# A change to a kernel

A Trainium2 kernel in Tile. Each change is traced through the code before it is run; then its result is given, and at the end why.

## The inputs

From the reference program:

~~~python
D_MODEL = 2048
BATCH = 1
SEQ = 256
DEPTH = 2
HEAD_DIM = 64
ATTN_BLOCK = 128
NORM_EPS = 1e-5
SWA_Q_HEADS = D_MODEL // 128
SWA_KV_HEADS = max(1, SWA_Q_HEADS // 8)
SWA_GROUP = SWA_Q_HEADS // SWA_KV_HEADS
SWA_WINDOW = 128
SWA_Q_W = SWA_Q_HEADS * HEAD_DIM
SWA_KV_W = SWA_KV_HEADS * HEAD_DIM
SSM_HEAD_DIM = 64
SSM_HEADS = D_MODEL // SSM_HEAD_DIM
SSM_D_INNER = SSM_HEADS * SSM_HEAD_DIM
SSM_GROUPS = 4
SSM_STATE = 128
SSM_BC_W = SSM_GROUPS * SSM_STATE
SSM_CONV = 4
SSM_CONV_DIM = SSM_D_INNER + 2 * SSM_BC_W
SSM_CHUNK = 128
DT_MIN = 1e-3
DT_MAX = 1e-1
AB_SPLITS = (SWA_Q_W,
             SWA_Q_W + SWA_KV_W,
             SWA_Q_W + 2 * SWA_KV_W,
             SWA_Q_W + 2 * SWA_KV_W + SSM_D_INNER,
             SWA_Q_W + 2 * SWA_KV_W + SSM_D_INNER + SSM_CONV_DIM)
AB_IN_W = AB_SPLITS[-1] + SSM_HEADS
AB_MIX_W = SWA_Q_W + SSM_D_INNER
DIL_HEADS = D_MODEL // HEAD_DIM
DIL_W = DIL_HEADS * HEAD_DIM
DIL_BRANCHES = ((128, 1), (512, 4), (2048, 16))
def setup_inputs(seed: int = 0) -> dict:
    key = jax.random.key(seed)
    ks = jax.random.split(key, 20)
    f32 = jnp.float32
    def dense(k, shape):
        return jax.random.normal(k, shape, f32) * (shape[-2] ** -0.5)
    def gain(k, shape):
        return 1.0 + 0.02 * jax.random.normal(k, shape, f32)
    dt = jnp.exp(jax.random.uniform(ks[11], (N_EVEN, SSM_HEADS), f32,
                                    math.log(DT_MIN), math.log(DT_MAX)))
    dt_bias = dt + jnp.log(-jnp.expm1(-dt))
    return {
        'x': jax.random.normal(ks[0], (BATCH, SEQ, D_MODEL), f32),
        'norm_mix': gain(ks[1], (DEPTH, D_MODEL)),
        'norm_ffn': gain(ks[2], (DEPTH, D_MODEL)),
        'w_up': dense(ks[3], (DEPTH, D_MODEL, D_FF)),
        'w_down': dense(ks[4], (DEPTH, D_FF, D_MODEL)),
        'ab_w_in': dense(ks[5], (N_EVEN, D_MODEL, AB_IN_W)),
        'ab_q_norm': gain(ks[6], (N_EVEN, HEAD_DIM)),
        'ab_k_norm': gain(ks[7], (N_EVEN, HEAD_DIM)),
        'ab_sinks': jax.random.normal(ks[8], (N_EVEN, SWA_Q_HEADS), f32),
        'ab_conv_w': jax.random.uniform(ks[9], (N_EVEN, SSM_CONV, SSM_CONV_DIM), f32, -0.5, 0.5),
        'ab_conv_b': jax.random.uniform(ks[10], (N_EVEN, SSM_CONV_DIM), f32, -0.1, 0.1),
        'ab_dt_bias': dt_bias,
        'ab_a_log': jnp.log(jax.random.uniform(ks[12], (N_EVEN, SSM_HEADS), f32, 1.0, 16.0)),
        'ab_d_skip': 1.0 + 0.1 * jax.random.normal(ks[13], (N_EVEN, SSM_HEADS), f32),
        'ab_gate_norm': gain(ks[14], (N_EVEN, SSM_D_INNER)),
        'ab_w_out': dense(ks[15], (N_EVEN, AB_MIX_W, D_MODEL)),
        'c_w_qkv': dense(ks[16], (N_ODD, D_MODEL, 3 * DIL_W)),
        'c_q_norm': gain(ks[17], (N_ODD, HEAD_DIM)),
        'c_k_norm': gain(ks[18], (N_ODD, HEAD_DIM)),
        'c_w_o': dense(ks[19], (N_ODD, DIL_W, D_MODEL)),
    }
def setup_inputs(seed=0):
    import zlib
    import numpy as np
    out = dict(_drawn_inputs(seed))
    spreads = {}
    factors = {'norm_ffn': 2.678,
     'ab_q_norm': 8.0,
     'ab_k_norm': 8.0,
     'ab_sinks': 122.522,
     'ab_gate_norm': 3.896,
     'c_q_norm': 99.486,
     'c_k_norm': 106.32}
    for name, (base, spread) in spreads.items():
        noise = np.random.default_rng([zlib.crc32(name.encode()), seed]).standard_normal(out[name].shape)
        drawn = base * np.exp(spread * noise) if base else spread * noise
        out[name] = jnp.asarray(drawn.astype(out[name].dtype))
    for name, factor in factors.items():
        out[name] = (out[name] * factor).astype(out[name].dtype)
    return out
~~~

## The kernel

This version passes the check below.

~~~python
from contextlib import ExitStack
import concourse.bass as bass
import concourse.tile as tile
from concourse import mybir
from concourse._compat import with_exitstack
F32 = mybir.dt.float32
F32R = mybir.dt.float32r
I32 = mybir.dt.int32
AF = mybir.ActivationFunctionType
OP = mybir.AluOpType
AX = mybir.AxisListType
D = 2048
T = 256
FF = 4 * D
EPS = 1e-5
NEG = -1e30
KD = D // 128
W = 512
KC = 2
NS = D // W
AQ, AK, AV, AZ, AX0, AB, AC, ADT = 0, 1024, 1152, 1280, 3328, 5376, 5888, 6400
R_MIX, R_FFN, R_GATE, R_CB, R_QK = 0, 32, 64, 80, 104
C_ID, C_TRI, C_CB, C_M0, C_M1, C_N1 = 0, 128, 256, 384, 768, 1152
C_ALL = 1536
R_ALL = 108
RAW = 4
AHEAD = 3
FREE = 1100.0
LIMIT = 1200.0
CAP = (2, 2, 2, 3)
XZ = ((0, 0), (1, 0), (0, 1), (2, 0), (1, 1), (3, 0), (2, 1), (3, 1))
@with_exitstack
def trunk(ctx: ExitStack, tc: tile.TileContext, x, norm_mix, norm_ffn, w_up, w_down, ab_w_in, ab_q_norm,
          ab_k_norm, ab_sinks, ab_conv_w, ab_conv_b, ab_dt_bias, ab_a_log, ab_d_skip, ab_gate_norm,
          ab_w_out, c_w_qkv, c_q_norm, c_k_norm, c_w_o, shapes, out):
    nc = tc.nc
    consts = ctx.enter_context(tc.tile_pool(name="consts", bufs=1))
    wpool = ctx.enter_context(tc.tile_pool(name="weights", bufs=4))
    slots = ctx.enter_context(tc.tile_pool(name="slots", bufs=18))
    work = ctx.enter_context(tc.tile_pool(name="work", bufs=11))
    small = ctx.enter_context(tc.tile_pool(name="small", bufs=4))
    accs = ctx.enter_context(tc.tile_pool(name="accs", bufs=4, space=bass.MemoryType.PSUM))
    auxs = ctx.enter_context(tc.tile_pool(name="auxs", bufs=4, space=bass.MemoryType.PSUM))
    dram = ctx.enter_context(tc.tile_pool(name="dram", bufs=1, space=bass.MemoryType.DRAM))
    ctx.enter_context(tc.manual_schedule())
    spent = {"V": 0.0, "S": 0.0, "PE": 0.0}
    class Engine:
        def __init__(self, engine, name, fixed, each):
            self.engine, self.name, self.fixed, self.each = engine, name, fixed, each
        def __getattr__(self, op):
            f = getattr(self.engine, op)
            def call(out, *a, **k):
                n = 1
                for d in out.shape[1:]:
                    n *= d
                spent[self.name] += self.fixed + n * self.each * (0.5 if op == "tensor_scalar" else 1)
                return f(out, *a, **k)
            return call
    V, S, PE = Engine(nc.vector, "V", 90, 1.04), Engine(nc.scalar, "S", 240, 0.83), Engine(nc.tensor, "PE", 0, 0.84)
    def slot(name):
        return slots.tile([128, 4, T], F32R, name=name, tag="slot")
    def w4(shape, name):
        return work.tile(shape, F32, name=name, tag="w4")
    def aux(name):
        return auxs.tile([128, W], F32, name=name, tag="aux")
    def f32(ap):
        return ap.bitcast(F32)
    nc.scalar.preload_act_table(AF.Exp)
    cst = consts.tile([128, C_ALL], F32, name="cst")
    par0 = w4([32, 128], "par0")
    nc.sync.dma_start(cst[:, :C_TRI], shapes[:, :C_TRI])
    nc.scalar.dma_start(par0, norm_mix.rearrange("l (k p) -> (l k) p", p=128))
    ident = cst[:, C_ID:C_ID + 128]
    res = consts.tile([128, 2, D], F32, name="res")
    xt = x.rearrange("b (t p) d -> p (b t) d", p=128)
    def load_x(j):
        nc.sync.dma_start(res[:, :, j * W:(j + 1) * W], xt[:, :, j * W:(j + 1) * W])
    gains = consts.tile([128, R_ALL], F32, name="gains")
    ones = consts.tile([128, 128], F32, name="ones")
    V.memset(ones, 1.0)
    pp = aux("pp")
    PE.transpose(pp[:, :32], par0, ident[:32, :32])
    V.tensor_copy(gains[:, :32], pp[:, :32])
    par = w4([108, 128], "par")
    nc.gpsimd.dma_start(par[R_FFN:R_GATE], norm_ffn.rearrange("l (k p) -> (l k) p", p=128))
    nc.gpsimd.dma_start(par[R_GATE:R_CB], ab_gate_norm.rearrange("l (k p) -> (l k) p", p=128))
    nc.gpsimd.dma_start(par[R_CB:R_QK], ab_conv_b.rearrange("l (k p) -> (l k) p", p=128))
    for i, g in enumerate((ab_q_norm, ab_k_norm, c_q_norm, c_k_norm)):
        for h in range(2):
            nc.gpsimd.dma_start(par[R_QK + i:R_QK + i + 1, h * 64:(h + 1) * 64], g)
    cw = w4([96, 128], "cw")
    nc.gpsimd.dma_start(cw, ab_conv_w.rearrange("l w (k p) -> (l w k) p", p=128))
    V.memset(par[0:32], 0.0)
    def rows(ap, n, name):
        t = consts.tile([128, n], F32, name=name)
        nc.gpsimd.dma_start(t, bass.AP(tensor=ap.tensor, offset=ap.offset, ap=[[0, 128], [1, n]]))
        return t
    dtb = rows(ab_dt_bias, 32, "dtb")
    alog = rows(ab_a_log, 32, "alog")
    dskip = rows(ab_d_skip, 32, "dskip")
    sinks = rows(ab_sinks, 16, "sinks")
    tri = cst[:, C_TRI:C_TRI + 128]
    cbm = cst[:, C_CB:C_CB + 128]
    mask0 = cst[:, C_M0:C_M0 + 384]
    mask1 = cst[:, C_M1:C_M1 + 384]
    mult1 = cst[:, C_N1:C_N1 + 384]
    cwT = consts.tile([128, 96], F32, name="cwT")
    def params():
        yield 16
        p = aux("pp")
        PE.transpose(p[:, :108], par, ident[:108, :108])
        PE.transpose(p[:, 128:224], cw, ident[:96, :96])
        V.tensor_copy(gains[:, R_FFN:], p[:, R_FFN:R_ALL])
        V.tensor_copy(cwT, p[:, 128:224])
        yield 4
    tasks = []
    done = set()
    clock = [0]
    def side(gen, label=None):
        tasks.append([clock[0], gen, label])
    def step(forced=False, skip=()):
        for t in tasks:
            if t not in skip and (forced or t[0] <= clock[0]):
                try:
                    d = next(t[1])
                    if d is None:
                        continue
                    t[0] = clock[0] + d
                except StopIteration:
                    tasks.remove(t)
                    if t[2] is not None:
                        done.add(t[2])
                return t
        return None
    load = {"V": 0.0, "S": 0.0}
    def tick():
        clock[0] += 1
        for e in load:
            load[e] = max(0.0, load[e] - FREE)
        ran = []
        while max(load.values()) < LIMIT and len(ran) < 4:
            before = dict(spent)
            t = step(skip=ran)
            if t is None:
                break
            ran.append(t)
            for e in load:
                load[e] += spent[e] - before[e] - 0.5 * (spent["PE"] - before["PE"])
    def need(label):
        while label not in done:
            assert step(True) or label in done, label
    def until(label):
        while label not in done:
            yield None
    def free(ps):
        done.add(id(ps))
    def rsqrt(v, scale, shape, name):
        a = small.tile(shape, F32, name=name + "a", tag="rs_a")
        y = small.tile(shape, F32, name=name + "y", tag="rs_y")
        t = small.tile(shape, F32, name=name + "t", tag="rs_t")
        V.tensor_scalar(a, v, scale, EPS, op0=OP.mult, op1=OP.add)
        V.tensor_scalar(t.bitcast(I32), a.bitcast(I32), 1, None, op0=OP.logical_shift_right)
        V.tensor_scalar(y.bitcast(I32), t.bitcast(I32), -1.0, float(0x5F3759DF), op0=OP.mult, op1=OP.add)
        for _ in range(3):
            V.tensor_tensor(t, y, y, op=OP.mult)
            V.scalar_tensor_tensor(t, t, -0.5, a, op0=OP.mult, op1=OP.mult)
            V.scalar_tensor_tensor(y, t, 1.5, y, op0=OP.add, op1=OP.mult)
        return y
    def split(hi, lo, src, gain=None):
        if gain is None:
            S.activation(hi, src, AF.Copy)
            V.tensor_tensor(lo, src, f32(hi), op=OP.subtract)
        else:
            S.activation(hi, src, AF.Copy, scale=gain)
            V.scalar_tensor_tensor(lo, src, gain, f32(hi), op0=OP.mult, op1=OP.subtract)
    units = []
    def unit(segs, ktiles, after, flip=False, needs={}):
        units.append((segs, ktiles, after, flip, needs))
    def run():
        todo = [(u, c) for u in units for c in range(0, len(u[1]), KC)]
        raws, parts = {}, {}
        def fetch(i):
            if i >= len(todo):
                return
            (segs, ktiles, *_), c = todo[i]
            kt = ktiles[c][0]
            raws[i] = raw = wpool.tile([128, KC, sum(s[2] for s in segs)], F32, name="wraw", bufs=RAW)
            o = 0
            for w, c0, m in segs:
                nc.sync.dma_start(raw[:, :, o:o + m],
                                  w[kt * 128:(kt + KC) * 128, c0:c0 + m].rearrange("(k p) c -> p k c", p=128))
                o += m
        def high(i):
            if i < len(todo):
                raw = raws[i]
                hi = wpool.tile([128, KC, raw.shape[2]], F32R, name="whi", bufs=AHEAD + 2)
                S.activation(hi, raw, AF.Copy)
                parts[i] = [hi]
        def low(i):
            if i < len(todo):
                raw = raws.pop(i)
                lo = wpool.tile([128, KC, raw.shape[2]], F32R, name="wlo", bufs=AHEAD + 1)
                V.tensor_tensor(lo, raw, f32(parts[i][0]), op=OP.subtract)
                parts[i].append(lo)
        for i in range(RAW):
            if i % 2 == 0:
                load_x(i // 2)
            fetch(i)
        for i in range(AHEAD):
            high(i)
            low(i)
            if i == 0:
                need(todo[0][0][4][0])
            if i % 2 == 0:
                load_x(2 + i // 2)
            fetch(RAW + i)
        high(AHEAD)
        nc.sync.dma_start(cst[:, C_TRI:], shapes[:, C_TRI:])
        pending = None
        before = ps = None
        kept, held = [], []
        for i, (u, c) in enumerate(todo):
            segs, ktiles, after, flip, needs = u
            n = sum(s[2] for s in segs)
            if i:
                low(i + AHEAD - 1)
                fetch(i + AHEAD - 1 + RAW)
                high(i + AHEAD)
            if pending is not None:
                pending[0](pending[1])
                pending = None
            if c == 0:
                if before is not None:
                    need(before)
                before = ps and id(ps)
                ps = [accs.tile([128, W], F32, name="acc") for _ in range(2)]
                kept.append(ps)
            if c in needs:
                need(needs[c])
            hi, lo = parts.pop(i)
            end = i == len(todo) - 1
            for k in range(KC):
                tick()
                first, last = c + k == 0, c + k == len(ktiles) - 1
                xh, xl, j = ktiles[c + k][1]()
                xh, xl = xh[:, j], xl[:, j]
                if flip:
                    for b in range(n // 128):
                        o = ps[b // 2][:, (b % 2) * T:(b % 2 + 1) * T]
                        wh, wl = hi[:, k, b * 128:(b + 1) * 128], lo[:, k, b * 128:(b + 1) * 128]
                        PE.matmul(o, wh, xh, start=first and b % 2 == 0, stop=False, skip_group_check=True)
                        PE.matmul(o, wh, xl, start=False, stop=False, skip_group_check=True)
                        PE.matmul(o, wl, xh, start=False, stop=last, skip_group_check=True)
                else:
                    rows = [(t, k, xh, xl) for t in range(2)]
                    if end:
                        held += rows
                        rows = sorted(held, key=lambda r: r[:2]) if last else []
                    for t, q, xh, xl in rows:
                        o = ps[t][:, :n]
                        h, l = xh[:, t * 128:(t + 1) * 128], xl[:, t * 128:(t + 1) * 128]
                        PE.matmul(o, h, hi[:, q], start=first, stop=False)
                        PE.matmul(o, h, lo[:, q], start=False, stop=False)
                        PE.matmul(o, l, hi[:, q], start=False, stop=last and q == k)
            if c + KC >= len(ktiles):
                pending = after, ps
        pending[0](pending[1])
    class Norm:
        def __init__(self, row, rowwise):
            self.row, self.rowwise = row, rowwise
            self.ss = small.tile([128, 2, NS], F32, name="ss", tag="ss", bufs=2)
            self.hi, self.lo = [None] * NS, [None] * NS
        def ktiles(self):
            return [(k, lambda k=k: (self.hi[k // 4], self.lo[k // 4], k % 4)) for k in range(KD)]
        def needs(self):
            return {4 * j: ("hT", self.row, j) for j in range(NS)}
        def stripe(self, j, wait=3):
            if wait:
                yield wait
            self.hi[j], self.lo[j] = slot("hThi"), slot("hTlo")
            ps = []
            for a in range(2):
                p = aux("xT")
                for b in range(2):
                    kt = 4 * j + 2 * a + b
                    for t in range(2):
                        PE.transpose(p[:, b * T + t * 128:b * T + (t + 1) * 128],
                                     res[:, t, kt * 128:(kt + 1) * 128], ident)
                ps.append(p)
                yield 2
            for a in range(2):
                for b in range(2):
                    g = gains[:, self.row + 4 * j + 2 * a + b:self.row + 4 * j + 2 * a + b + 1]
                    S.activation(self.hi[j][:, 2 * a + b], ps[a][:, b * T:(b + 1) * T], AF.Copy, scale=g)
                for b in range(2):
                    g = gains[:, self.row + 4 * j + 2 * a + b:self.row + 4 * j + 2 * a + b + 1]
                    V.scalar_tensor_tensor(self.lo[j][:, 2 * a + b], ps[a][:, b * T:(b + 1) * T], g,
                                           f32(self.hi[j][:, 2 * a + b]), op0=OP.mult, op1=OP.subtract)
                yield 2
        def squares(self, j, wait):
            yield wait + 1
            for t in range(2):
                junk = w4([128, W], "junk")
                S.activation(junk, res[:, t, j * W:(j + 1) * W], AF.Square, accum_out=self.ss[:, t, j:j + 1])
            yield 2
        def factors(self):
            for j in range(NS):
                yield from until(("ss", self.row, j))
            s = small.tile([128, 2], F32, name="sst", tag="sst")
            V.tensor_reduce(s, self.ss, axis=AX.X, op=OP.add)
            y = rsqrt(s, 1.0 / D, [128, 2], "n")
            self.rs = consts.tile([128, 2], F32, name=f"rs{self.row}")
            V.tensor_copy(self.rs, y)
            yield 2
            if self.rowwise:
                d = small.tile([128, T], F32, name="diag", tag="diag", bufs=1)
                for t in range(2):
                    V.tensor_scalar(d[:, t * 128:(t + 1) * 128], ident, self.rs[:, t:t + 1], None, op0=OP.mult)
                yield 8
                p = aux("rsb")
                PE.matmul(p[:, :T], ones, d, start=True, stop=True)
                yield 1
                self.rsb = small.tile([128, T], F32, name="rsb", tag="rsb", bufs=2)
                V.tensor_copy(self.rsb, p[:, :T])
                yield 1
        def begin(self, j, wait=3):
            side(self.stripe(j, wait), ("hT", self.row, j))
            side(self.squares(j, wait), ("ss", self.row, j))
            if j == NS - 1:
                side(self.factors(), ("rs", self.row))
        def rs_at(self, t):
            return self.rs[:, t:t + 1]
        def rsb2(self):
            return self.rsb[:, None, :].to_broadcast([128, 2, T])
    def head_norm(nm, ps, n, name):
        yield from until(("rs", nm.row))
        sq = w4([128, 2, n * 64], name + "sq")
        for t in range(2):
            S.activation(sq[:, t], ps[t][:, :n * 64], AF.Square, scale=nm.rs_at(t))
        yield 2
        s = small.tile([128, 2, n], F32, name=name + "s", tag="hn_s")
        V.tensor_reduce(s, sq.rearrange("p t (h e) -> p t h e", e=64), axis=AX.X, op=OP.add)
        y = rsqrt(s, 1.0 / 64, [128, 2, n], name)
        f = small.tile([128, 2, n], F32, name=name + "f", tag="hn_f")
        V.tensor_tensor(f, y, nm.rs[:, :, None].to_broadcast([128, 2, n]), op=OP.mult)
        yield 2
        return f
    def heads_T(nm, ps, gain, name, box):
        f = yield from head_norm(nm, ps, 8, name)
        qn = w4([128, 2, W], name + "n")
        for t in range(2):
            V.tensor_tensor(qn[:, t].rearrange("p (h e) -> p h e", e=64),
                            ps[t].rearrange("p (h e) -> p h e", e=64),
                            f[:, t, :, None].to_broadcast([128, 8, 64]), op=OP.mult)
        free(ps)
        yield 6
        qT = w4([128, 4, T], name + "T")
        for a in range(2):
            p = aux(name + "p")
            for b in range(2):
                for t in range(2):
                    PE.transpose(p[:, b * T + t * 128:b * T + (t + 1) * 128],
                                 qn[:, t, (2 * a + b) * 128:(2 * a + b + 1) * 128], ident)
            yield 1
            S.activation(qT[:, 2 * a:2 * a + 2], p.rearrange("p (b t) -> p b t", b=2), AF.Copy,
                         scale=gains[:, gain:gain + 1])
            yield 2
        box.append(qT)
        yield 1
    BL = ((0, 128), (128, 384))
    def pair(b, pre, first, qT, kT, vs, hi, lo, mask, mult=None, sink=None, post=None):
        yield from until(pre)
        if first is not None:
            yield from until(first)
        qT, kT = qT(), kT(b)
        sc = []
        for h in range(2):
            r = slice(h * 64, (h + 1) * 64)
            p = aux("sc")
            PE.matmul(p[:, 0:128], qT[r, b, 0:128], kT[r, 0:128], start=True, stop=True)
            PE.matmul(p[:, 128:384], qT[r, b, 128:256], kT[r, :], start=True, stop=True)
            sc.append(p)
        yield 1
        sm = w4([128, 2, 384], "sm")
        m = small.tile([128, 4], F32, name="m", tag="m")
        den = small.tile([128, 4], F32, name="den", tag="den")
        nm = small.tile([128, 4], F32, name="nm", tag="nm")
        es = small.tile([128, 4], F32, name="es", tag="es")
        for h in range(2):
            for i, (c0, c1) in enumerate(BL):
                V.tensor_tensor_reduce(sm[:, h, c0:c1], sc[h][:, c0:c1], mask[:, c0:c1], 0.125,
                                       -3e38 if sink is None else sink(b, h), OP.add, OP.max,
                                       m[:, 2 * h + i:2 * h + i + 1])
        V.tensor_scalar(nm, m, -1.0, None, op0=OP.mult)
        yield 2
        for h in range(2):
            for i, (c0, c1) in enumerate(BL):
                k = 2 * h + i
                S.activation(sm[:, h, c0:c1], sm[:, h, c0:c1], AF.Exp, bias=nm[:, k:k + 1],
                             accum_out=None if mult is not None else den[:, k:k + 1])
            if sink is not None:
                S.activation(es[:, 2 * h:2 * h + 2], nm[:, 2 * h:2 * h + 2], AF.Exp, bias=sink(b, h))
        yield 2
        if mult is not None:
            for h in range(2):
                for i, (c0, c1) in enumerate(BL):
                    k = 2 * h + i
                    V.tensor_tensor_reduce(sm[:, h, c0:c1], sm[:, h, c0:c1], mult[:, c0:c1], 1.0, 0.0,
                                           OP.mult, OP.add, den[:, k:k + 1])
        if sink is not None:
            V.tensor_tensor(den, den, es, op=OP.add)
        V.reciprocal(den, den)
        for h in range(2):
            for i, (c0, c1) in enumerate(BL):
                V.tensor_scalar(sm[:, h, c0:c1], sm[:, h, c0:c1], den[:, 2 * h + i:2 * h + i + 1], None,
                                op0=OP.mult)
        yield 3
        pts = w4([128, 2, 384], "pt")
        ps = []
        for h in range(2):
            p = aux("pT")
            for i in range(3):
                PE.transpose(p[:, i * 128:(i + 1) * 128], sm[:, h, i * 128:(i + 1) * 128], ident)
            ps.append(p)
        yield 1
        for h in range(2):
            S.activation(pts[:, h], ps[h][:, :384], AF.Copy)
        yield 2
        if post is not None:
            yield from until(post)
        o = aux("o")
        for h in range(2):
            r = slice(h * 64, (h + 1) * 64)
            PE.matmul(o[r, 0:T], vs(0, 2 * b + h), pts[:, h, 0:T], start=True, stop=False, skip_group_check=True)
            PE.matmul(o[r, 128:T], vs(1, 2 * b + h), pts[:, h, T:384], start=False, stop=True,
                      skip_group_check=True)
        yield 1
        split(hi()[:, b], lo()[:, b], o[:, :T])
        yield 1
    def add_stripe(ps, j, last=None):
        for t in range(2):
            r = res[:, t, j * W:(j + 1) * W]
            V.tensor_tensor(r, ps[t], r, op=OP.add)
            if last is not None:
                last(t, j)
        free(ps)
    def residual_units(w, ktiles, needs={}, nm=None, last=None):
        for j in range(NS):
            def after(ps, j=j):
                add_stripe(ps, j, last)
                if nm is not None:
                    nm.begin(j)
            unit([(w, j * W, W)], ktiles, after, needs=needs if j == 0 else {})
    win, wout = ab_w_in[0], ab_w_out[0]
    n0 = Norm(R_MIX, True)
    for j in range(NS):
        n0.begin(j, (0, 1, 4, 8)[j])
    side(params(), "params")
    mixh, mixl = [None] * 6, [None] * 6
    v0 = consts.tile([128, 2, 2, 64], F32, name="v0")
    k0T = consts.tile([128, 2, T], F32, name="k0T")
    dt = consts.tile([128, 2, 32], F32, name="dt")
    cum = consts.tile([128, 2, 32], F32, name="cum")
    ecum = consts.tile([128, 32], F32, name="ecum")
    dtd = consts.tile([128, 32], F32, name="dtd")
    dth = consts.tile([128, 2, 32], F32, name="dth")
    dsh = consts.tile([128, 32], F32, name="dsh")
    rsh = consts.tile([128, 2], F32, name="rsh")
    cumd = dram.tile([32, 2, 128], F32, name="cumd")
    btok = consts.tile([128, 4, 128], F32, name="btok")
    dtx = small.tile([128, 2, 32], F32, name="dtx", bufs=1)
    def keys0(ps):
        yield from until(("rs", n0.row))
        for t in range(2):
            S.activation(v0[:, t], ps[t][:, 128:256].rearrange("p (h e) -> p h e", e=64), AF.Copy,
                         scale=n0.rs_at(t))
        f = yield from head_norm(n0, ps, 2, "k")
        kn = w4([128, 2, 2, 2, 64], "kn")
        for t in range(2):
            V.tensor_tensor(kn[:, t],
                            ps[t][:, 0:128].rearrange("p (h e) -> p h e", e=64)[:, :, None, :]
                            .to_broadcast([128, 2, 2, 64]),
                            f[:, t, :, None, None].to_broadcast([128, 2, 2, 64]), op=OP.mult)
        yield from until("dtx")
        free(ps)
        yield 4
        p = aux("kTp")
        for h in range(2):
            for t in range(2):
                PE.transpose(p[:, h * T + t * 128:h * T + (t + 1) * 128],
                             kn[:, t, h].rearrange("p d e -> p (d e)"), ident)
        yield from until("params")
        V.tensor_scalar(k0T, p.rearrange("p (h t) -> p h t", h=2), gains[:, R_QK + 1:R_QK + 2], None, op0=OP.mult)
        yield 2
    def steps(ps):
        st = [128, 2, 32]
        yield from until(("rs", n0.row))
        V.tensor_scalar(rsh, n0.rs, 0.5, None, op0=OP.mult)
        for t in range(2):
            V.scalar_tensor_tensor(dtx[:, t], ps[t][:, 256:288], n0.rs_at(t), dtb, op0=OP.mult, op1=OP.add)
        done.add("dtx")
        e = small.tile(st, F32, name="sp_e", bufs=1)
        z = small.tile(st, F32, name="sp_z", bufs=1)
        q = small.tile(st, F32, name="sp_q", bufs=1)
        V.tensor_scalar(e, dtx, -1.0, None, op0=OP.mult)
        V.tensor_tensor(e, e, dtx, op=OP.min)
        S.activation(e, e, AF.Exp)
        yield 4
        V.tensor_scalar(z, e, 2.0, None, op0=OP.add)
        V.reciprocal(z, z)
        V.tensor_tensor(z, z, e, op=OP.mult)
        V.tensor_tensor(e, z, z, op=OP.mult)
        V.tensor_scalar(q, e, 1.0 / 17, 1.0 / 15, op0=OP.mult, op1=OP.add)
        yield 2
        for i, c in enumerate((13, 11, 9, 7, 5, 3, 1)):
            V.tensor_tensor(q, q, e, op=OP.mult)
            V.tensor_scalar(q, q, 1.0 / c, None, op0=OP.add)
            if i == 3:
                yield 4
        V.scalar_tensor_tensor(q, q, 2.0, z, op0=OP.mult, op1=OP.mult)
        V.scalar_tensor_tensor(dt, dtx, 0.0, q, op0=OP.max, op1=OP.add)
        a = small.tile([128, 32], F32, name="aexp", bufs=1)
        S.activation(a, alog, AF.Exp)
        yield 1
        da = small.tile(st, F32, name="da", bufs=1)
        V.tensor_scalar(a, a, -1.0, None, op0=OP.mult)
        V.tensor_tensor(da, dt, a[:, None, :].to_broadcast(st), op=OP.mult)
        V.tensor_scalar(dth, dt, 0.5, None, op0=OP.mult)
        V.tensor_scalar(dsh, dskip, 0.5, None, op0=OP.mult)
        yield 9
        p = aux("cump")
        d2 = da.rearrange("p c h -> p (c h)")
        PE.matmul(p[:, 0:64], tri, d2, start=True, stop=True)
        PE.matmul(p[:, 64:128], ones, d2, start=True, stop=True)
        V.tensor_copy(cum, p[:, 0:64].rearrange("p (c h) -> p c h", c=2))
        V.tensor_tensor(dtd, p[:, 64:96], cum[:, 0], op=OP.subtract)
        pr = aux("cumr")
        for c in range(2):
            PE.matmul(pr[0:32, c * 128:(c + 1) * 128], da[:, c], tri, start=True, stop=True)
        cr = small.tile([32, 2, 128], F32, name="cumrow", bufs=1)
        V.tensor_copy(cr, pr[0:32, 0:T].rearrange("p (c t) -> p c t", c=2))
        nc.scalar.dma_start(cumd, cr)
        S.activation(ecum, cum[:, 1], AF.Exp)
        S.activation(dtd, dtd, AF.Exp)
        yield 2
        V.tensor_scalar(ecum, ecum, 0.25, None, op0=OP.mult)
        yield 2
    def after_kvd(ps):
        side(keys0(ps), "k0T")
        side(steps(ps), "steps")
    unit([(win, AK, 256), (win, ADT, 32)], n0.ktiles(), after_kvd, needs=n0.needs())
    def swa(u, ps):
        box = []
        side(heads_T(n0, ps, R_QK, "q", box), ("q0T", u))
        def alloc():
            mixh[u], mixl[u] = slot("mixh"), slot("mixl")
            return
            yield 2
        side(alloc())
        for b in range(4):
            side(pair(b, ("q0T", u), ("swa", u, b - 2) if b > 1 else None, lambda: box[0], lambda b: k0T[:, u], lambda t, h: v0[:, t, u],
                                   lambda: mixh[u], lambda: mixl[u], mask0,
                                   sink=lambda b, h: sinks[:, 8 * u + 2 * b + h:8 * u + 2 * b + h + 1]),
                 ("swa", u, b))
        def finish():
            for b in range(4):
                yield from until(("swa", u, b))
        side(finish(), ("mix", u))
    for u in range(2):
        unit([(win, AQ + u * W, W)], n0.ktiles(), lambda ps, u=u: swa(u, ps))
    def conv(ps, ch, y):
        pre = w4([128, 4, T], "pre")
        for a in range(2):
            V.tensor_tensor(pre[:, 2 * a:2 * a + 2], ps[a].rearrange("p (b t) -> p b t", b=2), n0.rsb2(), op=OP.mult)
        free(ps)
        yield 2
        for b in range(4):
            c = ch + b
            S.activation(y[:, b], pre[:, b], AF.Identity, scale=cwT[:, 72 + c:73 + c],
                         bias=gains[:, R_CB + c:R_CB + c + 1])
        yield 4
        for b in range(4):
            c = ch + b
            for k in (1, 2, 3):
                o = 24 * (3 - k) + c
                V.scalar_tensor_tensor(y[:, b, k:], pre[:, b, :T - k], cwT[:, o:o + 1], y[:, b, k:],
                                       op0=OP.mult, op1=OP.add)
            yield 1
        yield 1
        th = w4([128, 4, T], "th")
        S.activation(th, y, AF.Tanh, scale=0.5)
        yield 1
        V.scalar_tensor_tensor(y, th, 1.0, y, op0=OP.add, op1=OP.mult)
        yield 5
    bc = {}
    def conv_b(ps):
        bc["B"] = BT = w4([128, 4, T], "BT")
        yield from conv(ps, 16, BT)
        p = aux("btp")
        for g in range(4):
            PE.transpose(p[:, g * 128:(g + 1) * 128], BT[:, g, 0:128], ident)
        yield 1
        V.tensor_copy(btok, p.rearrange("p (g n) -> p g n", g=4))
        yield 2
    def conv_c(ps):
        bc["C"] = CT = w4([128, 4, T], "CT")
        yield from conv(ps, 20, CT)
    unit([(win, AB, W)], n0.ktiles(), lambda ps: side(conv_b(ps), "B"), flip=True)
    unit([(win, AC, W)], n0.ktiles(), lambda ps: side(conv_c(ps), "C"), flip=True)
    dxs, wts = {}, {}
    def decays(g):
        yield from until("steps")
        wt = []
        for c in range(2):
            w = w4([128, 8, 128], "wt")
            nc.scalar.dma_start(w, bass.AP(tensor=cumd.tensor, offset=cumd.offset + g * 8 * T + c * 128,
                                           ap=[[0, 128], [T, 8], [1, 128]]))
            wt.append(w)
        yield from until("B")
        yield from until("C")
        p = aux("cbp")
        cb = small.tile([128, 2, 128], F32, name="cb", tag="cb", bufs=2)
        for c in range(2):
            PE.matmul(p[:, c * 128:(c + 1) * 128], bc["B"][:, g, c * 128:(c + 1) * 128],
                      bc["C"][:, g, c * 128:(c + 1) * 128], start=True, stop=True)
        yield 1
        V.tensor_tensor(cb, p[:, :T].rearrange("p (c t) -> p c t", c=2),
                        cbm[:, None, :].to_broadcast([128, 2, 128]), op=OP.mult)
        yield 1
        for c in range(2):
            for h in range(8):
                V.tensor_scalar(wt[c][:, h], wt[c][:, h], cum[:, c, g * 8 + h:g * 8 + h + 1], 0.0,
                                op0=OP.subtract, op1=OP.min)
            yield 2
            S.activation(wt[c], wt[c], AF.Exp)
            yield 2
            V.tensor_tensor(wt[c], wt[c], cb[:, c:c + 1, :].to_broadcast([128, 8, 128]), op=OP.mult)
            yield 2
        wts[g] = wt
    def ssd(g, ps):
        y = w4([128, 4, T], "xc")
        yield from conv(ps, 4 * g, y)
        xdt, dx = w4([128, 2, W], "xdt"), w4([128, 2, W], "dx")
        hs = slice(g * 8, g * 8 + 8)
        for t in range(2):
            p = aux("xtok")
            for b in range(4):
                PE.transpose(p[:, b * 128:(b + 1) * 128], y[:, b, t * 128:(t + 1) * 128], ident)
            yield 1
            p3 = p.rearrange("p (h e) -> p h e", e=64)
            V.tensor_tensor(xdt[:, t].rearrange("p (h e) -> p h e", e=64), p3,
                            dth[:, t, hs, None].to_broadcast([128, 8, 64]), op=OP.mult)
            V.tensor_tensor(dx[:, t].rearrange("p (h e) -> p h e", e=64), p3,
                            dsh[:, hs, None].to_broadcast([128, 8, 64]), op=OP.mult)
            yield 1
        xh = w4([128, 2, W], "xh")
        xds, hst = xh[:, 0], xh[:, 1]
        V.tensor_tensor(xds.rearrange("p (h e) -> p h e", e=64), xdt[:, 0].rearrange("p (h e) -> p h e", e=64),
                        dtd[:, hs, None].to_broadcast([128, 8, 64]), op=OP.mult)
        yield 4
        p = aux("hst")
        PE.matmul(p, btok[:, g], xds, start=True, stop=True)
        yield 1
        S.activation(hst, p, AF.Copy)
        yield 1
        yield from until(("wt", g))
        wt = wts[g]
        for t in range(2):
            yp = aux("yp")
            for h in range(8):
                PE.matmul(yp[:, h * 64:(h + 1) * 64], wt[t][:, h], xdt[:, t, h * 64:(h + 1) * 64],
                          start=True, stop=True)
            if t == 1:
                yo = aux("yo")
                PE.matmul(yo, bc["C"][:, g, 128:T], hst, start=True, stop=True)
            yield 1
            if t == 1:
                ys = xh[:, 0]
                V.tensor_tensor(ys.rearrange("p (h e) -> p h e", e=64), yo.rearrange("p (h e) -> p h e", e=64),
                                ecum[:, hs, None].to_broadcast([128, 8, 64]), op=OP.mult)
                V.tensor_tensor(dx[:, t], dx[:, t], ys, op=OP.add)
            V.tensor_tensor(dx[:, t], yp, dx[:, t], op=OP.add)
            yield 1
        dxs[g] = dx
    def gate(g, ps):
        z, th = w4([128, 2, W], "z"), w4([128, 2, W], "zth")
        for t in range(2):
            S.activation(z[:, t], ps[t], AF.Copy, scale=n0.rs_at(t))
            S.activation(th[:, t], ps[t], AF.Tanh, scale=rsh[:, t:t + 1])
            if t:
                free(ps)
            yield 1
        yield 1
        V.scalar_tensor_tensor(z, th, 1.0, z, op0=OP.add, op1=OP.mult)
        yield 1
        yield from until(("y", g))
        y = dxs[g]
        V.tensor_tensor(z, z, y, op=OP.mult)
        yield 4
        s = small.tile([128, 2], F32, name="gs", tag="gs")
        for t in range(2):
            S.activation(y[:, t], z[:, t], AF.Square, accum_out=s[:, t:t + 1])
        yield 2
        r = rsqrt(s, 0.25 / W, [128, 2], "g")
        for t in range(2):
            V.tensor_scalar(z[:, t], z[:, t], r[:, t:t + 1], 0.5, op0=OP.mult, op1=OP.mult)
        yield 5
        hi, lo = slot("mixh"), slot("mixl")
        mixh[2 + g], mixl[2 + g] = hi, lo
        for a in range(2):
            p = aux("yT")
            for b in range(2):
                for t in range(2):
                    PE.transpose(p[:, b * T + t * 128:b * T + (t + 1) * 128],
                                 z[:, t, (2 * a + b) * 128:(2 * a + b + 1) * 128], ident)
            yield 1
            k = R_GATE + 4 * g + 2 * a
            for b in range(2):
                S.activation(hi[:, 2 * a + b], p[:, b * T:(b + 1) * T], AF.Copy, scale=gains[:, k + b:k + b + 1])
            for b in range(2):
                V.scalar_tensor_tensor(lo[:, 2 * a + b], p[:, b * T:(b + 1) * T], gains[:, k + b:k + b + 1],
                                       f32(hi[:, 2 * a + b]), op0=OP.mult, op1=OP.subtract)
            yield 1
    def after_x(g, ps):
        side(ssd(g, ps), ("y", g))
        side(decays(g), ("wt", g))
    for g, z in XZ:
        if z:
            unit([(win, AZ + g * W, W)], n0.ktiles(), lambda ps, g=g: side(gate(g, ps), ("mix", 2 + g)))
        else:
            unit([(win, AX0 + g * W, W)], n0.ktiles(), lambda ps, g=g: after_x(g, ps), flip=True)
    n1 = Norm(R_FFN, True)
    residual_units(wout, [(i, lambda i=i: (mixh[i // 4], mixl[i // 4], i % 4)) for i in range(24)],
                   {4 * i: ("mix", i) for i in range(6)}, n1)
    NB = FF // W
    def mlp(layer, nm, nxt, last=None):
        wu, wd = w_up[layer], w_down[layer]
        u = {}
        def squared(i, ps):
            yield from until(("rs", nm.row))
            u[i] = slot("uh"), slot("ul")
            ts = []
            for a in range(2):
                t = w4([128, 2, T], "relu")
                V.scalar_tensor_tensor(t, ps[a].rearrange("p (b t) -> p b t", b=2), 0.0, nm.rsb2(),
                                       op0=OP.max, op1=OP.mult)
                ts.append(t)
            free(ps)
            yield 2
            for a in range(2):
                S.activation(ts[a], ts[a], AF.Square)
                S.activation(u[i][0][:, 2 * a:2 * a + 2], ts[a], AF.Copy)
            yield 2
            for a in range(2):
                V.tensor_tensor(u[i][1][:, 2 * a:2 * a + 2], ts[a], f32(u[i][0][:, 2 * a:2 * a + 2]),
                                op=OP.subtract)
            yield 2
        def after_up(i, ps):
            side(squared(i, ps), ("u", layer, i))
        def up(i):
            unit([(wu, i * W, W)], nm.ktiles(), lambda ps: after_up(i, ps), flip=True, needs=nm.needs() if i == 0 else {})
        def down(i):
            kts = [(4 * (2 * i + b) + k, (lambda b=b, k=k: u[2 * i + b] + (k,))) for b in range(2) for k in range(4)]
            fin = i == NB // 2 - 1
            residual_units(wd, kts, {4 * b: ("u", layer, 2 * i + b) for b in range(2)}, nxt if fin else None,
                           last if fin else None)
        up(0)
        up(1)
        for i in range(1, NB // 2):
            up(2 * i)
            up(2 * i + 1)
            down(i - 1)
        down(NB // 2 - 1)
    n2 = Norm(R_MIX + 16, False)
    mlp(0, n1, n2)
    wqkv = c_w_qkv[0]
    oh, ol = [None] * 4, [None] * 4
    def dilated(g):
        boxes = [[], []]
        vb = []
        def after_qk(i, ps):
            side(heads_T(n2, ps, R_QK + 2 + i, "qk"[i], boxes[i]), ("qk", g, i))
            if i == 1:
                def alloc():
                    oh[g], ol[g] = slot("oh"), slot("ol")
                    return
                    yield 2
                side(alloc())
                for b in range(4):
                    side(pair(b, ("qk", g, 1), ("dil", g, b - CAP[g]) if b >= CAP[g] else None, lambda: boxes[0][0], lambda b: boxes[1][0][:, b],
                              lambda t, h: vb[0][:, t, h * 64:(h + 1) * 64],
                              lambda: oh[g], lambda: ol[g], mask1, mult=mult1, post=("v", g)), ("dil", g, b))
                def finish():
                    for b in range(4):
                        yield from until(("dil", g, b))
                side(finish(), ("o", g))
        def values(ps):
            v = w4([128, 2, W], "v")
            vb.append(v)
            for t in range(2):
                S.activation(v[:, t], ps[t], AF.Copy, scale=n2.rs_at(t))
            free(ps)
            yield 2
        def qk():
            for i in range(2):
                unit([(wqkv, i * D + g * W, W)], n2.ktiles(), lambda ps, i=i: after_qk(i, ps),
                     needs=n2.needs() if g == 0 and i == 0 else {})
        def v():
            unit([(wqkv, 2 * D + g * W, W)], n2.ktiles(), lambda ps: side(values(ps), ("v", g)))
        return qk, v
    parts = [dilated(g) for g in range(4)]
    for g, i in ((0, 0), (0, 1), (1, 0), (1, 1), (2, 0), (3, 0), (2, 1), (3, 1)):
        parts[g][i]()
    n3 = Norm(R_FFN + 16, True)
    residual_units(c_w_o[0], [(i, (lambda i=i: (oh[i // 4], ol[i // 4], i % 4))) for i in range(16)],
                   {4 * g: ("o", g) for g in range(4)}, n3)
    ot = out.rearrange("b (t p) d -> p (b t) d", p=128)
    def store(t, j):
        nc.scalar.dma_start(ot[:, t, j * W:(j + 1) * W], res[:, t, j * W:(j + 1) * W])
    mlp(1, n3, None, last=store)
    run()
_INS = ['x', 'norm_mix', 'norm_ffn', 'w_up', 'w_down', 'ab_w_in', 'ab_q_norm', 'ab_k_norm', 'ab_sinks', 'ab_conv_w',
        'ab_conv_b', 'ab_dt_bias', 'ab_a_log', 'ab_d_skip', 'ab_gate_norm', 'ab_w_out', 'c_w_qkv', 'c_q_norm',
        'c_k_norm', 'c_w_o']
_OUTS = [((1, 256, 2048), 'float32')]
def _shapes():
    import numpy as np
    c = np.zeros((128, C_ALL), np.float32)
    i = np.arange(128)
    low = i[:, None] <= i[None, :]
    c[:, C_ID:C_ID + 128] = np.eye(128)
    c[:, C_TRI:C_TRI + 128] = low
    c[:, C_CB:C_CB + 128] = 0.25 * low
    own = i[:, None] - i[None, :]
    prev = own + 128
    c[:, C_M0:C_M0 + 384] = np.where(np.concatenate([own >= 0, prev <= 127, own >= 0], 1), 0, NEG)
    dist = np.concatenate([own, prev, own], 1)
    n = np.where(dist >= 0, (dist <= 128) + (dist % 4 == 0) * 1 + (dist % 16 == 0) * 1, 0)
    c[:, C_M1:C_M1 + 384] = np.where(n > 0, 0, NEG)
    c[:, C_N1:C_N1 + 384] = n
    return c
def kernel(**inputs):
    import numpy as _np
    import concourse.bacc as _bacc
    import concourse.tile as _tile
    from concourse import mybir as _mybir
    from concourse.bass_utils import run_bass_kernel_spmd as _run
    nc = _bacc.Bacc("TRN2", target_bir_lowering=False, num_devices=1)
    arrays, args = {}, []
    for name in _INS + ['shapes']:
        a = _shapes() if name == 'shapes' else _np.ascontiguousarray(inputs[name])
        arrays[f"in_{name}_dram"] = a
        args.append(nc.dram_tensor(f"in_{name}_dram", a.shape, _mybir.dt.from_np(a.dtype), kind="ExternalInput").ap())
    for i, (shape, dtype) in enumerate(_OUTS):
        dt = _mybir.dt.from_np(_np.dtype(dtype))
        args.append(nc.dram_tensor(f"out_{i}_dram", shape, dt, kind="ExternalOutput").ap())
    with _tile.TileContext(nc) as tc:
        trunk(tc, *args)
    r = _run(nc, [arrays], core_ids=[0])
    got = tuple(r.results[0][f"out_{i}_dram"] for i in range(len(_OUTS)))
    return got[0]
~~~

## The check

Each version is built for the chip and then run in the instruction-level simulator with its race detector on. The run must end, and the outputs must be finite and agree with the reference within bounds. A version can fail by a data race, a semaphore race, a deadlock, NaN or inf, wrong values, a read of memory that it has not written, or a refusal by the build. The simulator fills memory that was never written with NaN and refuses most reads of bytes that still belong to an earlier tile. Tile gives a tile its slot at its first write; tiles of one tag take their slots in the order in which the code first writes them, while other ready work may be reordered; a deadlock over slots is found when the kernel is built.

## Change 1, to the kernel above

~~~diff
--- before.py
+++ after.py
@@ -37,7 +37,7 @@
     consts = ctx.enter_context(tc.tile_pool(name="consts", bufs=1))
     wpool = ctx.enter_context(tc.tile_pool(name="weights", bufs=4))
     slots = ctx.enter_context(tc.tile_pool(name="slots", bufs=18))
-    work = ctx.enter_context(tc.tile_pool(name="work", bufs=11))
+    work = ctx.enter_context(tc.tile_pool(name="work", bufs=10))
     small = ctx.enter_context(tc.tile_pool(name="small", bufs=4))
     accs = ctx.enter_context(tc.tile_pool(name="accs", bufs=4, space=bass.MemoryType.PSUM))
     auxs = ctx.enter_context(tc.tile_pool(name="auxs", bufs=4, space=bass.MemoryType.PSUM))
@@ -196,10 +196,18 @@
                 hi = wpool.tile([128, KC, raw.shape[2]], F32R, name="whi", bufs=AHEAD + 2)
                 S.activation(hi, raw, AF.Copy)
                 parts[i] = [hi]
+                if by_dma(i):
+                    lo = wpool.tile([128, KC, raw.shape[2]], F32, name="wlo", bufs=AHEAD + 2)
+                    S.activation(lo, f32(hi), AF.Copy, scale=-1.0)
+                    nc.gpsimd.dma_start(lo, raw, accum_op=OP.add)
+                    parts[i].append(lo.bitcast(F32R))
+                    raws.pop(i)
+        def by_dma(i):
+            return i > 32 and i % 3 == 0
         def low(i):
-            if i < len(todo):
+            if i < len(todo) and not by_dma(i):
                 raw = raws.pop(i)
-                lo = wpool.tile([128, KC, raw.shape[2]], F32R, name="wlo", bufs=AHEAD + 1)
+                lo = wpool.tile([128, KC, raw.shape[2]], F32R, name="wlo", bufs=AHEAD + 2)
                 V.tensor_tensor(lo, raw, f32(parts[i][0]), op=OP.subtract)
                 parts[i].append(lo)
         for i in range(RAW):
~~~

### Trace

1. The diff, by hunk.
 - `work` pool: `bufs=11` becomes `bufs=10`. This touches tag `w4` only, whose largest tiles are `[128, 4, T]` and `[128, 8, 128]`, 4096 bytes per partition.
 - `high`: for `by_dma(i)`, a `wlo` tile declared F32 is written by `S.activation(... scale=-1.0)`, then by a gpsimd DMA with `accum_op=OP.add` from `raw`. It is stored as `lo.bitcast(F32R)`, and `raws.pop(i)` follows.
 - `by_dma(i)`: `i > 32 and i % 3 == 0`.
 - `low`: skips those i; its `wlo` has `bufs=AHEAD + 2`, 5 instead of 4.

2. Space. One `w4` slot goes (4096 bytes) and one `wlo` slot comes (2 * 512 * 4 = 4096 bytes). The sum is unchanged, so space closes.

3. Is the accumulating DMA legal? The Trainium skill (DMA: Bandwidth & Descriptors) ties accumulate to GpSimd issue, and this is `nc.gpsimd`. Source `raw` and destination `lo` are both F32, both in SBUF, 128 partitions, contiguous rows. No cast arises. The value is -hi + raw, the same difference as before. The tile is F32 while the matmul reads it as F32R; the printed lines do not show whether the builder wants an F32R producer, so that remains a small open risk.

4. Are `parts[i]` and `raws` in order? For i = 33, `high(33)` runs in the trip where `i + AHEAD` = 33, i.e. trip 30, and appends both parts. `low(33)` runs in trip 31 and skips. Trip 33 unpacks `hi, lo`. `low(34)` in trip 32 pops its own raw. `fetch(i + 6)` runs before `high(i + 3)`, so `raws[33]` exists. The DMA overwrites what ACT wrote and is read by PE; these are tile accesses that Tile orders with semaphores, and the same skill page's warning about a second access during the read-modify-write is met by those waits. Closed.

5. Does `wlo` with 5 slots suffice? At trip i, `high(i+3)` may write `wlo` for i+3 while i, i+1, i+2 are live: 4 tiles, plus i-1 finishing. `low(i+2)` precedes `high(i+3)` in the code, so first writes stay in index order. Closed.

6. Can `w4` live with 10? The side tasks fix the code order. `load` counts only what `tick` runs, so the new ACT work in `high` does not shift side tasks. XZ gives units x0, x1, z0, x2, ... at 16 ticks each. Count ticks from the start of unit x1, when `after_x(0, ps)` starts `ssd(0)` and `decays(0)`.
 - `conv` for ssd(0): tick 1 `pre`, 3 `y`, 7 to 10 the tap sums, 12 `th`, 13 the product, then `yield 5` to tick 18.
 - `decays(0)` writes two `wt`, needs C, and then finishes its wt pair.
 - At tick 17 unit z0 begins; `after_x(1, ps)` has started `ssd(1)` and `decays(1)`. `ssd(1)` writes its `pre`; `decays(1)` writes two more `wt` at once, since "steps" is done.

7. Ticks 18 to 22 by hand. Tick 18: transposes of `y` for t = 0. Tick 19: `xdt` and `dx` get their first writes, 2 * 622 = 1244 of V load, which is above `LIMIT` 1200 and pushes ssd(1)'s `y` to tick 20. Tick 20: transposes for t = 1, the last read of ssd(0)'s `y`; then ssd(1)'s `y` is written. Live now: BT, CT, wt0 x2, wt1 x2, xdt0, dx0, pre1, y1. That is 10, all slots.

8. The next first write in the code is `xh` of ssd(0), near tick 22: `V.tensor_tensor(xds...)`. It is the eleventh live tile. With 11 slots it fits. With 10, which tile could be freed without it?
 - pre1: last read is the k = 3 tap on V, near tick 26, behind the blocked `xds` on V's in-order queue.
 - y1: its taps are on V too, also behind.
 - wt0[0]: last read by the `yp` matmuls near tick 28, behind `PE.matmul(p, btok[:, g], xds, ...)` on PE, and that reads `xds`.
 - wt0[1], xdt0, dx0: read later still.
 - wt1: its scaling is on V, behind.
 - BT and CT: needed by decays(1) to (3), and CT also by ssd(0) to (3).
 Every holder waits for `xds`, and `xds` waits for a holder. The cycle closes.

9. Could delay from `load` dissolve the overlap? ssd(0) stands earlier in `tasks` than ssd(1), so it is served first when both are ready. The overlap could vanish if `pre1` died before `xh` of ssd(0) is written, or if `wt1` were written after ssd(0) ends. `decays(1)`'s first step needs only an unblocked tick, and ssd(1)'s `pre` and `y` or `th` and `y` hold two slots until tick 29 or so, while `xh` lives from 22 to 31. A slip of a few ticks still meets 11.

10. Other phases: at x2, BT, CT, dx0, z0, zth0, xdt1, dx1, xh1 and wt1 x2 make 10, which just fits. So the overlap of ssd(0) and ssd(1), two x units in succession, is the one place that needs the eleventh slot.

11. Weighing. The DMA accumulate and the `wlo` ring hold, apart from the small doubt over the F32R producer. The slot cycle on `w4` follows from the code order and does not depend on run timing; a slot deadlock is found at build. The forecast is a deadlock at `xh` of ssd(0), during unit z0.

Verdict before the run: it deadlocks (chance of passing: 7 in 100).

### Result

The version deadlocked.

~~~text
DeadlockException: Deadlock detected!
Tile xh_2476 (needed by I-2477, InstTensorTensor from kernel.py::57) is waiting for a slot of tag 'w4' of pool 'work' (bufs=10); all of that tag's slots are held by BT_1379, CT_1773, dx_2414, pre_2333, wt_2214, wt_2216, wt_2393, wt_2395, xc_2332, xdt_2413.
Tile wraw_2499 (needed by I-2500, InstDMACopy from kernel.py::190) is waiting for a slot of tag 'wraw' (without tag= or offset=, a tile's tag is its name) of pool 'weights' (bufs=4); all of that tag's slots are held by wraw_2382, wraw_2409, wraw_2438, wraw_2472.
If the tiles on a line above must be live at the same time, raise bufs= for their tag or give some of them another tag.
  line 865, in kernel: with _tile.TileContext(nc) as tc:
~~~

## Trying a fix

Steps 7 and 8 found it: `xh_2476` is the eleventh `w4` tile beside the ten holders listed, with `bufs=10`; the `wraw_2499` line is a follow-on. An eleventh slot is needed; its 4096 bytes come from the fifth `wlo` slot, since step 2's total then stays at the passing version's.

~~~diff
--- before.py
+++ after.py
@@ -38,5 +38,5 @@
     wpool = ctx.enter_context(tc.tile_pool(name="weights", bufs=4))
     slots = ctx.enter_context(tc.tile_pool(name="slots", bufs=18))
-    work = ctx.enter_context(tc.tile_pool(name="work", bufs=10))
+    work = ctx.enter_context(tc.tile_pool(name="work", bufs=11))
     small = ctx.enter_context(tc.tile_pool(name="small", bufs=4))
     accs = ctx.enter_context(tc.tile_pool(name="accs", bufs=4, space=bass.MemoryType.PSUM))
@@ -198,5 +198,5 @@
                 parts[i] = [hi]
                 if by_dma(i):
-                    lo = wpool.tile([128, KC, raw.shape[2]], F32, name="wlo", bufs=AHEAD + 2)
+                    lo = wpool.tile([128, KC, raw.shape[2]], F32, name="wlo", bufs=AHEAD + 1)
                     S.activation(lo, f32(hi), AF.Copy, scale=-1.0)
                     nc.gpsimd.dma_start(lo, raw, accum_op=OP.add)
@@ -208,5 +208,5 @@
             if i < len(todo) and not by_dma(i):
                 raw = raws.pop(i)
-                lo = wpool.tile([128, KC, raw.shape[2]], F32R, name="wlo", bufs=AHEAD + 2)
+                lo = wpool.tile([128, KC, raw.shape[2]], F32R, name="wlo", bufs=AHEAD + 1)
                 V.tensor_tensor(lo, raw, f32(parts[i][0]), op=OP.subtract)
                 parts[i].append(lo)
~~~

The `w4` ring returns to its passing 11 slots, and the side tasks keep their order. With four `wlo` slots, `high(i + 3)` waits only for the matmuls of trip i - 1, which stand earlier in the code, so no cycle arises. Space equals the passing version's. The deadlock may have hidden a refusal of the F32 tile that the matmuls read as F32R; that is the main remaining risk. Chance of passing: 73 in 100.

The patched version was refused by the build.

~~~text
DOES NOT COMPILE: [INTERNAL_ERROR] [NCC_INLA001] Unhandled exception with message: === BIR verification failed ===
Reason: Instruction output is consumed by FP32r matmult I-1299 but is not rounded to FP32r
Instruction: I-1150
Opcode: Activation
Instruction Source: (Activation: I-1150)Source Kernel "kernel:"File "kernel.py",line 57
Output index: 0
Argument AP:
Access Pattern: [[1024,128],[1,1024]]
Offset: 0
Memory Location: {wlo_1149}@SB<0,96416>(128x4096)#Internal DebugInfo: <wlo_1149||[128, 2, 512]>
[cut]
~~~

### A second try, on top of the first

The first try removed the slot deadlock; the refusal it hid now shows. The message, cut at its end, names Activation I-1150, whose output in `wlo_1149` feeds FP32r matmult I-1299 unrounded. That is `S.activation(lo, f32(hi), AF.Copy, scale=-1.0)` into the tile that the change declared F32; `lo.bitcast(F32R)` renames the bytes and rounds nothing. The DMA also writes this tile, with an unrounded F32 sum, and likely would be refused next. A repair needs every write of `lo` to come from an engine with F32R output. So -hi goes to an F32R `lo`, the DMA adds its F32 view into `raw`, which no matmul reads, and `low` lets ScalarE round the finished difference into `lo`. `raw` then stays until `low`, as in the passing version.

~~~diff
--- before.py
+++ after.py
@@ -198,14 +198,16 @@
                 parts[i] = [hi]
                 if by_dma(i):
-                    lo = wpool.tile([128, KC, raw.shape[2]], F32, name="wlo", bufs=AHEAD + 1)
+                    lo = wpool.tile([128, KC, raw.shape[2]], F32R, name="wlo", bufs=AHEAD + 1)
                     S.activation(lo, f32(hi), AF.Copy, scale=-1.0)
-                    nc.gpsimd.dma_start(lo, raw, accum_op=OP.add)
-                    parts[i].append(lo.bitcast(F32R))
-                    raws.pop(i)
+                    nc.gpsimd.dma_start(raw, f32(lo), accum_op=OP.add)
+                    parts[i].append(lo)
         def by_dma(i):
             return i > 32 and i % 3 == 0
         def low(i):
-            if i < len(todo) and not by_dma(i):
+            if i < len(todo):
                 raw = raws.pop(i)
+                if by_dma(i):
+                    S.activation(parts[i][1], raw, AF.Copy)
+                    return
                 lo = wpool.tile([128, KC, raw.shape[2]], F32R, name="wlo", bufs=AHEAD + 1)
                 V.tensor_tensor(lo, raw, f32(parts[i][0]), op=OP.subtract)
~~~

Both writes of `lo` are now ScalarE outputs in F32R, as for `hi`, and the DMA is F32 to F32 without a cast. The values are raw - hi, rounded as VectorE's are. `low(i + 2)` pops `raw` before `fetch(i + 6)`, so four `wraw` slots suffice, and no space is added. ScalarE waits for a DMA whose inputs stand earlier, so no cycle arises. A further complaint about the accumulating DMA remains possible. Chance of passing: 85 in 100.

The patched version passed the check.

The run confirms the patched version under the check; it was not run on a chip. It cures both faults. The second try's "needs every write of `lo` to come from an engine" exceeds the message, which faults one Activation's output. The first try's "follow-on" for `wraw_2499` is likely, not shown. The fifth `wlo` slot is given up, and a ScalarE copy is added.

## Why change 1 failed

The rule for the first fault is Tile's: a tile takes its slot at its first write and keeps it until its last access. Before the change the eleventh `w4` slot protected these lines: `xh` of `ssd(0)` could be written while every other holder was still in use.

The second fault falls under a rule of the compiler back end's verifier, stated in its message: an output that an FP32r matmult consumes must be rounded to FP32r. Before the change, `low` wrote each `wlo` tile through VectorE into a tile declared F32R, and a bitcast at the reader does not replace that.

On a chip. The build stops while the instructions are being ordered, so no program exists and nothing reaches a chip.

The trace in hindsight. The forecast was right, by the reported cause. Step 8 decided it: its ten holders are the ten printed, and the blocked tile is the `xh` it named. The cost in step 7 recounts: `xdt` and `dx` at two V calls of about 622 make 1244, above `LIMIT` 1200. The tick numbers run early: `pre_2333` was made at tick 17 or later, and the `wraw` fetches numbered between it and `xh_2476`, one per two ticks, put `xh` at tick 25 or later rather than 22.

One detail of step 6 is false: `decays(1)` does not write its `wt` pair at once. The two V calls for `pre` of `ssd(1)` also cost about 1244, which ends that tick, and `wraw_2382`, fetched in a later trip, is numbered before `wt_2393`. The set of live tiles is unchanged by this. Step 8's "its scaling is on V, behind" fits step 6 even for the first `wt` tile of `decays(1)`: with its write at tick 17, its `V.tensor_tensor` with `cb` would be due about tick 23, behind `xh` near tick 22. Both tiles are held in any case for the later `yp` matmuls of `ssd(1)`, which stand behind the blocked matmul on PE. Two other claims exceed their evidence. Step 9's "A slip of a few ticks still meets 11" estimates the load rule without tracing every tick. Step 10's "the one place" rests on one other phase being counted. The patched version shows that 11 slots suffice throughout, not that 10 would elsewhere.

Step 3 named the second fault, but as "a small open risk": the deadlock hid a certain refusal. Its "the same difference as before" leaves out the rounding to F32R that VectorE's write had done. Step 5's ring of five was not run to an end, since both tries use four `wlo` slots.

To carry over. When a change takes a buffer from a shared tag to pay for another, count that tag's live tiles where two side tasks overlap, and check whether every holder's last reader waits for the next first write or sits behind it on an engine whose order is fixed (here by `tc.manual_schedule()`). When it also changes who writes a matmul operand, check the dtype at the writer, not only the bitcast at the reader.
